# mLSTM head normalisation: mean and variance sums moved from accumulating matmuls to VectorE adds in `rstd`

A Trainium2 kernel in raw Bass, reviewed for correctness before it was run.

## The reference

~~~python
import jax, jax.numpy as jnp
from jax import lax
import numpy as np
D_MODEL = 1024
BATCH = 1
SEQ = 512
DEPTH = 1
CHUNK = 64
EPS = 1e-6
GMLP_BLOCK = 128
GMLP_GROUPS = 4
GMLP_GROUP_DIM = 128
GMLP_WIDTH = GMLP_GROUPS * GMLP_GROUP_DIM
HG_HEADS = 8
HG_DK = 128
HG_DV = D_MODEL // HG_HEADS
HG_WIDTH = HG_HEADS * HG_DK
HG_VWIDTH = HG_HEADS * HG_DV
N_BRANCH = 2
D_FF = 4 * D_MODEL
IN_SPLITS = (GMLP_WIDTH, GMLP_WIDTH, HG_WIDTH, HG_WIDTH, HG_VWIDTH, HG_VWIDTH, D_MODEL, D_MODEL)
IN_COLS = sum(IN_SPLITS)
def rmsnorm(x, g):
    xf = x.astype(jnp.float32)
    y = xf * lax.rsqrt(jnp.mean(xf * xf, axis=-1, keepdims=True) + EPS)
    return (y * g.astype(jnp.float32)).astype(x.dtype)
def layernorm(x, g, b):
    xf = x.astype(jnp.float32)
    mu = jnp.mean(xf, axis=-1, keepdims=True)
    xc = xf - mu
    y = xc * lax.rsqrt(jnp.mean(xc * xc, axis=-1, keepdims=True) + EPS)
    return (y * g.astype(jnp.float32) + b.astype(jnp.float32)).astype(x.dtype)
def chunk_causal_mask(n):
    c = jnp.arange(n) // CHUNK
    return c[None, :] <= c[:, None]
def gmlp_branch(zu, zv, ln_g, ln_b, w_s, b_s):
    B, S, _ = zu.shape
    nb = S // GMLP_BLOCK
    u = jax.nn.gelu(zu, approximate=False)
    v = layernorm(jax.nn.gelu(zv, approximate=False), ln_g, ln_b)
    v = v.reshape(B, nb, GMLP_BLOCK, GMLP_GROUPS, GMLP_GROUP_DIM)
    w = jnp.where(chunk_causal_mask(GMLP_BLOCK)[None], w_s, 0).astype(v.dtype)
    mixed = jnp.einsum('gqp,bnpgc->bnqgc', w, v) + b_s.T.astype(v.dtype)[None, None, :, :, None]
    return u * mixed.reshape(B, S, GMLP_WIDTH)
def hgrn2_lower_bounds(lb_param):
    p = jax.nn.softmax(lb_param.astype(jnp.float32), axis=0)
    return jnp.cumsum(p, axis=0) - p[0]
def hgrn2_chunkwise(q, k, v, log_f):
    B, S, H, DK = q.shape
    DV = v.shape[-1]
    nc = S // CHUNK
    def to_chunks(t):
        return t.reshape(B, nc, CHUNK, H, t.shape[-1]).transpose(1, 0, 3, 2, 4)
    tri = jnp.tril(jnp.ones((CHUNK, CHUNK), dtype=bool))[:, :, None]
    def step(state, inp):
        qb, kb, vb, gb = inp
        cum = jnp.cumsum(gb, axis=2)
        o_inter = jnp.einsum('bhtk,bhkv->bhtv', qb * jnp.exp(cum), state)
        rel = cum[:, :, :, None, :] - cum[:, :, None, :, :]
        decay = jnp.exp(jnp.where(tri, rel, -jnp.inf))
        scores = jnp.einsum('bhtk,bhsk,bhtsk->bhts', qb, kb, decay)
        o_intra = jnp.einsum('bhts,bhsv->bhtv', scores, vb)
        last = cum[:, :, -1:, :]
        k_dec = kb * jnp.exp(last - cum)
        state = state * jnp.exp(last[:, :, 0, :])[..., None] + jnp.einsum('bhsk,bhsv->bhkv', k_dec, vb)
        return state, o_inter + o_intra
    state0 = jnp.zeros((B, H, DK, DV), jnp.float32)
    _, out = lax.scan(step, state0, (to_chunks(q), to_chunks(k), to_chunks(v), to_chunks(log_f)))
    return out.transpose(1, 0, 3, 2, 4).reshape(B, S, H, DV)
def hgrn2_branch(zq, zf, zi, zo, lb, layer_idx, norm_g):
    B, S, _ = zq.shape
    dt = zq.dtype
    zf32 = zf.astype(jnp.float32)
    if layer_idx == 0:
        log_f = jax.nn.log_sigmoid(zf32)
        k = jax.nn.sigmoid(-zf32)
    else:
        f = lb[None, None, :] + (1.0 - lb[None, None, :]) * jax.nn.sigmoid(zf32)
        log_f = jnp.log(f)
        k = 1.0 - f
    q = jax.nn.silu(zq.astype(jnp.float32))
    heads = lambda t, d: t.reshape(B, S, HG_HEADS, d)
    o = hgrn2_chunkwise(heads(q, HG_DK), heads(k, HG_DK),
                        heads(zi.astype(jnp.float32), HG_DV), heads(log_f, HG_DK))
    o = rmsnorm(o, norm_g) * jax.nn.silu(heads(zo.astype(jnp.float32), HG_DV))
    return o.reshape(B, S, HG_VWIDTH).astype(dt)
def first_inputs(seed: int = 0) -> dict:
    key = jax.random.key(seed)
    ks = jax.random.split(key, 16)
    n = jax.random.normal
    f32 = jnp.float32
    return {
        "x": n(ks[0], (BATCH, SEQ, D_MODEL), f32),
        "w_in": n(ks[1], (DEPTH, D_MODEL, IN_COLS), f32) * D_MODEL ** -0.5,
        "gmlp_ln_g": 1.0 + 0.05 * n(ks[2], (DEPTH, GMLP_WIDTH), f32),
        "gmlp_ln_b": 0.02 * n(ks[3], (DEPTH, GMLP_WIDTH), f32),
        "gmlp_ws": n(ks[4], (DEPTH, GMLP_GROUPS, GMLP_BLOCK, GMLP_BLOCK), f32) * GMLP_BLOCK ** -0.5,
        "gmlp_bs": 1.0 + 0.05 * n(ks[5], (DEPTH, GMLP_GROUPS, GMLP_BLOCK), f32),
        "w_up_a": n(ks[6], (DEPTH, GMLP_WIDTH, D_MODEL), f32) * GMLP_WIDTH ** -0.5,
        "hg_lb": 0.5 * n(ks[7], (DEPTH, HG_WIDTH), f32),
        "hg_norm_g": 1.0 + 0.05 * n(ks[8], (DEPTH, HG_DV), f32),
        "w_up_b": n(ks[9], (DEPTH, HG_VWIDTH, D_MODEL), f32) * HG_VWIDTH ** -0.5,
        "w_out": n(ks[10], (DEPTH, D_MODEL, D_MODEL), f32) * D_MODEL ** -0.5,
        "norm_mix": 1.0 + 0.05 * n(ks[11], (DEPTH, D_MODEL), f32),
        "norm_ffn": 1.0 + 0.05 * n(ks[12], (DEPTH, D_MODEL), f32),
        "w_ff1": n(ks[13], (DEPTH, D_MODEL, D_FF), f32) * D_MODEL ** -0.5,
        "w_ff2": n(ks[14], (DEPTH, D_FF, D_MODEL), f32) * (0.5 * D_FF ** -0.5),
        "final_norm": 1.0 + 0.05 * n(ks[15], (D_MODEL,), f32),
    }
def first_block(x, w_in, gmlp_ln_g, gmlp_ln_b, gmlp_ws, gmlp_bs, w_up_a, hg_lb, hg_norm_g,
              w_up_b, w_out, norm_mix, norm_ffn, w_ff1, w_ff2, final_norm):
    split_points = [int(s) for s in np.cumsum(IN_SPLITS)[:-1]]
    lower_bounds = hgrn2_lower_bounds(hg_lb)
    for l in range(DEPTH):
        h = rmsnorm(x, norm_mix[l])
        proj = h @ w_in[l]
        zu, zv, zq, zf, zi, zo, g_a, g_b = jnp.split(proj, split_points, axis=-1)
        y_a = gmlp_branch(zu, zv, gmlp_ln_g[l], gmlp_ln_b[l], gmlp_ws[l], gmlp_bs[l]) @ w_up_a[l]
        y_b = hgrn2_branch(zq, zf, zi, zo, lower_bounds[l], l, hg_norm_g[l]) @ w_up_b[l]
        mix = jax.nn.sigmoid(g_a) * y_a + jax.nn.sigmoid(g_b) * y_b
        x = x + mix @ w_out[l]
        h = rmsnorm(x, norm_ffn[l])
        x = x + jnp.square(jax.nn.relu(h @ w_ff1[l])) @ w_ff2[l]
    return rmsnorm(x, final_norm)
DEPTH_2 = 2
N_MIXERS = 2
CONV_K = 4
M_INNER = 2 * D_MODEL
M_HEADS = 4
M_DV = M_INNER // M_HEADS
M_DK = M_DV // 2
M_CHUNK = 64
R_WIDTH = 3 * D_MODEL // 2
R_BLOCKS = 8
R_BS = R_WIDTH // R_BLOCKS
LRU_C = 8.0
N_A = (DEPTH_2 + 1) // 2
N_B = DEPTH_2 // 2
def rmsnorm_2(x, g):
    xf = x.astype(jnp.float32)
    y = xf * lax.rsqrt(jnp.mean(xf * xf, axis=-1, keepdims=True) + EPS)
    return (y * g.astype(jnp.float32)).astype(x.dtype)
def causal_dwconv(x, w, b):
    s = x.shape[1]
    xp = jnp.pad(x, ((0, 0), (CONV_K - 1, 0), (0, 0)))
    y = b + xp[:, 0:s] * w[0]
    for j in range(1, CONV_K):
        y = y + xp[:, j:j + s] * w[j]
    return y
def mlstm_chunkwise(q, k, v, log_i, log_f):
    b, h, s, dk = q.shape
    dv = v.shape[-1]
    L = M_CHUNK
    nc = s // L
    def to_chunks(t):
        t = t.reshape((b, h, nc, L) + t.shape[3:])
        return jnp.moveaxis(t, 2, 0)
    qc, kc, vc, ic, fc = (to_chunks(t) for t in (q, k, v, log_i, log_f))
    causal = jnp.tril(jnp.ones((L, L), dtype=bool))
    def step(carry, inp):
        C, n, m = carry
        qb, kb, vb, ib, fb = inp
        F = jnp.cumsum(fb, axis=-1)
        D = F[..., :, None] - F[..., None, :] + ib[..., None, :]
        D = jnp.where(causal, D, -jnp.inf)
        m_t = jnp.maximum(F + m[..., None], jnp.max(D, axis=-1))
        decay = jnp.exp(F + m[..., None] - m_t)
        W = jnp.exp(D - m_t[..., None])
        Sm = jnp.einsum('bhtk,bhsk->bhts', qb, kb) * W
        num = (decay[..., None] * jnp.einsum('bhtk,bhkv->bhtv', qb, C)
               + jnp.einsum('bhts,bhsv->bhtv', Sm, vb))
        den = decay * jnp.einsum('bhtk,bhk->bht', qb, n) + jnp.sum(Sm, axis=-1)
        hb = num / jnp.maximum(jnp.abs(den), jnp.exp(-m_t))[..., None]
        w_last = W[..., -1, :]
        d_last = decay[..., -1]
        C_new = d_last[..., None, None] * C + jnp.einsum('bhs,bhsk,bhsv->bhkv', w_last, kb, vb)
        n_new = d_last[..., None] * n + jnp.einsum('bhs,bhsk->bhk', w_last, kb)
        return (C_new, n_new, m_t[..., -1]), hb
    init = (jnp.zeros((b, h, dk, dv), jnp.float32),
            jnp.zeros((b, h, dk), jnp.float32),
            jnp.zeros((b, h), jnp.float32))
    _, hs = lax.scan(step, init, (qc, kc, vc, ic, fc))
    return jnp.moveaxis(hs, 0, 2).reshape(b, h, s, dv)
def mlstm_mixer(u, w_in, conv_w, conv_b, w_q, w_k, w_v, b_i, b_f, norm_w, skip, w_out):
    bsz, s, _ = u.shape
    proj = u @ w_in
    xm, z, o_pre, i_pre, f_pre = jnp.split(
        proj, [M_INNER, 2 * M_INNER, 3 * M_INNER, 3 * M_INNER + M_HEADS], axis=-1)
    xc = jax.nn.silu(causal_dwconv(xm, conv_w, conv_b))
    xch = xc.reshape(bsz, s, M_HEADS, M_DV)
    xmh = xm.reshape(bsz, s, M_HEADS, M_DV)
    q = jnp.einsum('bshd,hde->bhse', xch, w_q).astype(jnp.float32) * (M_DK ** -0.5)
    k = jnp.einsum('bshd,hde->bhse', xch, w_k).astype(jnp.float32)
    v = jnp.einsum('bshd,hde->bhse', xmh, w_v).astype(jnp.float32)
    log_i = jnp.transpose((i_pre + b_i).astype(jnp.float32), (0, 2, 1))
    log_f = jnp.transpose(jax.nn.log_sigmoid((f_pre + b_f).astype(jnp.float32)), (0, 2, 1))
    h_tilde = jnp.transpose(mlstm_chunkwise(q, k, v, log_i, log_f), (0, 2, 1, 3))
    o = jax.nn.sigmoid(o_pre.astype(jnp.float32)).reshape(bsz, s, M_HEADS, M_DV)
    hh = o * h_tilde
    mu = jnp.mean(hh, axis=-1, keepdims=True)
    var = jnp.mean(jnp.square(hh - mu), axis=-1, keepdims=True)
    hn = ((hh - mu) * lax.rsqrt(var + EPS)).reshape(bsz, s, M_INNER)
    hn = (hn * norm_w.astype(jnp.float32)).astype(u.dtype)
    y = (hn + skip * xc) * jax.nn.silu(z)
    return y @ w_out
def linear_scan(a, bt):
    def step(hc, ab):
        a_t, b_t = ab
        hc = a_t * hc + b_t
        return hc, hc
    h0 = jnp.zeros((a.shape[0], a.shape[2]), jnp.float32)
    _, hs = lax.scan(step, h0, (jnp.moveaxis(a, 1, 0), jnp.moveaxis(bt, 1, 0)))
    return jnp.moveaxis(hs, 0, 1)
def rglru_mixer(u, w_in, conv_w, conv_b, w_a, b_a, w_x, b_x, lam, w_out):
    bsz, s, _ = u.shape
    proj = u @ w_in
    xr, g = jnp.split(proj, [R_WIDTH], axis=-1)
    xc = causal_dwconv(xr, conv_w, conv_b)
    xb = xc.reshape(bsz, s, R_BLOCKS, R_BS)
    r = jax.nn.sigmoid(jnp.einsum('bsnc,ncd->bsnd', xb, w_a).reshape(bsz, s, R_WIDTH) + b_a)
    ig = jax.nn.sigmoid(jnp.einsum('bsnc,ncd->bsnd', xb, w_x).reshape(bsz, s, R_WIDTH) + b_x)
    log_a = -LRU_C * r.astype(jnp.float32) * jax.nn.softplus(-lam.astype(jnp.float32))
    a = jnp.exp(log_a)
    bt = jnp.sqrt(-jnp.expm1(2.0 * log_a)) * (ig * xc).astype(jnp.float32)
    hs = linear_scan(a, bt).astype(u.dtype)
    y = hs * jax.nn.silu(g)
    return y @ w_out
def second_inputs(seed: int = 0) -> dict:
    key = jax.random.key(seed)
    ks = iter(jax.random.split(key, 32))
    nrm = lambda shape, scale: jax.random.normal(next(ks), shape, jnp.float32) * scale
    i_w = 3 * M_INNER + 2 * M_HEADS
    lam_u = jax.random.uniform(next(ks), (N_B, R_WIDTH), jnp.float32, 0.9, 0.999)
    sig = lam_u ** (1.0 / LRU_C)
    b_f = jnp.broadcast_to(jnp.linspace(3.0, 6.0, M_HEADS, dtype=jnp.float32), (N_A, M_HEADS))
    return {
        "x": nrm((BATCH, SEQ, D_MODEL), 1.0),
        "ln_g": 1.0 + nrm((DEPTH_2, D_MODEL), 0.05),
        "final_g": 1.0 + nrm((D_MODEL,), 0.05),
        "m_w_in": nrm((N_A, D_MODEL, i_w), D_MODEL ** -0.5),
        "m_conv_w": nrm((N_A, CONV_K, M_INNER), CONV_K ** -0.5),
        "m_conv_b": nrm((N_A, M_INNER), 0.02),
        "m_w_q": nrm((N_A, M_HEADS, M_DV, M_DK), M_DV ** -0.5),
        "m_w_k": nrm((N_A, M_HEADS, M_DV, M_DK), M_DV ** -0.5),
        "m_w_v": nrm((N_A, M_HEADS, M_DV, M_DV), M_DV ** -0.5),
        "m_b_i": nrm((N_A, M_HEADS), 0.1),
        "m_b_f": b_f + nrm((N_A, M_HEADS), 0.1),
        "m_norm_w": 1.0 + nrm((N_A, M_INNER), 0.05),
        "m_skip": 1.0 + nrm((N_A, M_INNER), 0.05),
        "m_w_out": nrm((N_A, M_INNER, D_MODEL), M_INNER ** -0.5),
        "r_w_in": nrm((N_B, D_MODEL, 2 * R_WIDTH), D_MODEL ** -0.5),
        "r_conv_w": nrm((N_B, CONV_K, R_WIDTH), CONV_K ** -0.5),
        "r_conv_b": nrm((N_B, R_WIDTH), 0.02),
        "r_w_a": nrm((N_B, R_BLOCKS, R_BS, R_BS), R_BS ** -0.5),
        "r_b_a": nrm((N_B, R_WIDTH), 0.02),
        "r_w_x": nrm((N_B, R_BLOCKS, R_BS, R_BS), R_BS ** -0.5),
        "r_b_x": nrm((N_B, R_WIDTH), 0.02),
        "r_lam": jnp.log(sig / (1.0 - sig)),
        "r_w_out": nrm((N_B, R_WIDTH, D_MODEL), R_WIDTH ** -0.5),
    }
def second_block(x, ln_g, final_g, m_w_in, m_conv_w, m_conv_b, m_w_q, m_w_k, m_w_v, m_b_i, m_b_f,
              m_norm_w, m_skip, m_w_out, r_w_in, r_conv_w, r_conv_b, r_w_a, r_b_a, r_w_x, r_b_x,
              r_lam, r_w_out):
    for layer in range(DEPTH_2):
        u = rmsnorm_2(x, ln_g[layer])
        j = layer // N_MIXERS
        if layer % N_MIXERS == 0:
            y = mlstm_mixer(u, m_w_in[j], m_conv_w[j], m_conv_b[j], m_w_q[j], m_w_k[j], m_w_v[j],
                            m_b_i[j], m_b_f[j], m_norm_w[j], m_skip[j], m_w_out[j])
        else:
            y = rglru_mixer(u, r_w_in[j], r_conv_w[j], r_conv_b[j], r_w_a[j], r_b_a[j],
                            r_w_x[j], r_b_x[j], r_lam[j], r_w_out[j])
        x = x + y
    return rmsnorm_2(x, final_g)
def setup_inputs(seed=0):
    out = dict(first_inputs(seed))
    for name, value in second_inputs(seed + 1).items():
        if name != "x":
            out[name + "_2"] = value
    return out
def reference(
    x, w_in, gmlp_ln_g, gmlp_ln_b, gmlp_ws, gmlp_bs, w_up_a, hg_lb, hg_norm_g, w_up_b, w_out,
    norm_mix, norm_ffn, w_ff1, w_ff2, final_norm, ln_g_2, final_g_2, m_w_in_2, m_conv_w_2,
    m_conv_b_2, m_w_q_2, m_w_k_2, m_w_v_2, m_b_i_2, m_b_f_2, m_norm_w_2, m_skip_2, m_w_out_2,
    r_w_in_2, r_conv_w_2, r_conv_b_2, r_w_a_2, r_b_a_2, r_w_x_2, r_b_x_2, r_lam_2, r_w_out_2,
):
    x = first_block(
        x, w_in, gmlp_ln_g, gmlp_ln_b, gmlp_ws, gmlp_bs, w_up_a, hg_lb, hg_norm_g, w_up_b,
        w_out, norm_mix, norm_ffn, w_ff1, w_ff2, final_norm,
    )
    return second_block(
        x, ln_g_2, final_g_2, m_w_in_2, m_conv_w_2, m_conv_b_2, m_w_q_2, m_w_k_2, m_w_v_2,
        m_b_i_2, m_b_f_2, m_norm_w_2, m_skip_2, m_w_out_2, r_w_in_2, r_conv_w_2, r_conv_b_2,
        r_w_a_2, r_b_a_2, r_w_x_2, r_b_x_2, r_lam_2, r_w_out_2,
    )
_drawn_inputs = setup_inputs
def setup_inputs(seed=0):
    import zlib
    import numpy as np
    out = dict(_drawn_inputs(seed))
    spreads = {}
    factors = {'gmlp_ln_g': 2.756,
     'gmlp_ln_b': 7.13,
     'm_b_i_2': 64.0,
     'm_skip_2': 3.602,
     'r_b_a_2': 49.057,
     'r_b_x_2': 24.757,
     'gmlp_bs': 2.86,
     'hg_norm_g': 3.04,
     'm_norm_w_2': 3.03}
    for name, (base, spread) in spreads.items():
        noise = np.random.default_rng([zlib.crc32(name.encode()), seed]).standard_normal(out[name].shape)
        drawn = base * np.exp(spread * noise) if base else spread * noise
        out[name] = __import__('jax').numpy.asarray(drawn.astype(out[name].dtype))
    for name, factor in factors.items():
        out[name] = (out[name] * factor).astype(out[name].dtype)
    return out
~~~

## The kernel before

This version passed the check below.

Parts that the change does not touch are left out, as marked.

~~~python
from contextlib import ExitStack
import concourse.bass as bass
from concourse import mybir
F32 = mybir.dt.float32
F32R = mybir.dt.float32r
U8 = mybir.dt.uint8
ALU = mybir.AluOpType
ACT = mybir.ActivationFunctionType
P = 128
S = 512
NT = S // P
D = 1024
DT = D // P
EPS = 1e-6
RING = 4
PANEL = 8 * P
CHUNK = 64
NCH = S // CHUNK
GG = 4
HH = 8
LEVELS = [1, 2, 4, 8, 16, 32, 64, 128, 256]
NMASK = 8
M_BANK = [4, 5, 5, 6, 6, 7, 7, 4]
M_AT = [0, 0, 256, 0, 256, 0, 256, 0]
M_FREED = {0: 1, 2: 1, 4: 1, 6: 2, 7: 2}
M_TURNS = NMASK + NMASK - len(M_FREED)
MH = 4
MT = 4
MQ = 2
RG = 4
RT = 3
RW = 1536
G_P, G_T = 0, 0
H_P, H_T, H_N = 8, 8, 4
U_P, U_T, U_N = 40, 40, 8
O_P, O_T = 72, 72
F_P, F_T, F_N = 80, 80, 16
M_P, M_NP, M_T, M_NT = 144, 20, 144, 32
R_P, R_NP, R_T, R_NT = 224, 10, 272, 20
N_PANELS = 264
# ... lines 41 to 55 left out
M_AP, M_AB, M_BP, M_BT, M_DP, M_DT = plan_mlstm()
AUX_G = {4: 4, 5: 3, 6: 3, 7: 3}
AUX_H = {4: 6, 5: 5, 6: 5, 7: 5}
H_AUX = {4: 3, 5: 2, 6: 2, 7: 3}
AUX_N1 = {b: AUX_H[b] + HH * H_AUX[b] for b in H_AUX}
AUX_N2 = {**AUX_N1, 4: AUX_N1[4] + 1}
AUX_MP = {**AUX_N2, 4: AUX_N2[4] + 2}
AUX_M = {4: AUX_MP[4], 5: AUX_MP[5] + 1, 6: AUX_MP[6] + 1, 7: AUX_MP[7] + 1}
M_AUX = {4: 2, 5: 3, 6: 2, 7: 1}
AUX_N3 = {b: AUX_M[b] + MH * M_AUX[b] for b in AUX_M}
AUX_N4 = {**AUX_N3, 4: AUX_N3[4] + 1}
AUX_E = {**AUX_N4, 4: AUX_N4[4] + 1}
NORM_AUX = [3, AUX_N1[4], AUX_N2[4], AUX_N2[4] + 1, AUX_N3[4], AUX_N4[4]]
ROWS = {}
# ... lines 70 to 82 left out
SHEET_ROWS = [max(at + n for s, at, n in ROWS.values() if s == sheet) for sheet in range(3)]
# ... lines 84 to 109 left out
def two_blocks(nc, A, out, stop=None):
    ctx = ExitStack()
    with ctx:
        def sem(name):
            return ctx.enter_context(nc.semaphore(name))
# ... lines 115 to 151 left out
        K = 1024
# ... lines 153 to 157 left out
        H_AT = 48 * K
# ... lines 159 to 200 left out
        PAD = 4
# ... lines 202 to 214 left out
        ww = sb("ww", [P, 2, S], F32, a)
        og = sb("og", [P, MT, S], F32, a)
        zs = sb("zs", [P, MT, S], F32, a)
        over = [at_qkv]
# ... lines 219 to 223 left out
        assert over[0] <= at_st + 4 * (1280 + 2 * S)
        enm, den, nr = hf[:, 1, :], hf[:, 0, :], sq[:, 0, :]
        bcol = sb("bcol", [P, NT, MH], F32, a)
        wg = sb("wg", [P, DT, 8], F32, a)
# ... lines 228 to 266 left out
        bank = [ctx.enter_context(nc.psum_tensor(f"bank{b}", [P, S], F32)) for b in range(8)]
# ... lines 268 to 323 left out
        fr_made = sem("fr_made")
        ff_made = sem("ff_made")
        fhi_made = sem("fhi_made")
        f_made = sem("f_made")
        gates_loaded = sem("gates_loaded")
        gates_hi = sem("gates_hi")
        gates_split = sem("gates_split")
        gates_done = sem("gates_done")
        g8_made = sem("g8_made")
        gf_done = sem("gf_done")
        gpre_made = sem("gpre_made")
        gsoft_made = sem("gsoft_made")
        gb_made = sem("gb_made")
        b_turned = sem("b_turned")
        bcol_made = sem("bcol_made")
        den_used = sem("den_used")
        t_made = sem("t_made")
        m_cast = sem("m_cast")
        enm_made = sem("enm_made")
        r_cast = sem("r_cast")
        arg_made = sem("arg_made")
        w_made = sem("w_made")
        xmhi_made = sem("xmhi_made")
        xm_made = sem("xm_made")
        conv_made = sem("conv_made")
        xc_made = sem("xc_made")
        xchi_made = sem("xchi_made")
        xcs_made = sem("xcs_made")
        scores_done = sem("scores_done")
        st_made = sem("st_made")
        den_done = sem("den_done")
        num_done = sem("num_done")
        absden_made = sem("absden_made")
        hh_made = sem("hh_made")
        mean_done = sem("mean_done")
        hc_made = sem("hc_made")
        msq_made = sem("msq_made")
        var_done = sem("var_done")
        mrs_made = sem("mrs_made")
        y_made = sem("y_made")
        yhi_made = sem("yhi_made")
        ys_made = sem("ys_made")
        c8_made = sem("c8_made")
        gw_zero = sem("gw_zero")
        gw_loaded = sem("gw_loaded")
        gw_hi_made = sem("gw_hi_made")
        gw_split = sem("gw_split")
        gw_used = sem("gw_used")
        rchi_made = sem("rchi_made")
        rcs_made = sem("rcs_made")
        ra_made = sem("ra_made")
        rroot_in = sem("rroot_in")
        rroot = sem("rroot")
        ry_made = sem("ry_made")
        ryhi_made = sem("ryhi_made")
        rys_made = sem("rys_made")
        yf_made = sem("yf_made")
        y_turned = sem("y_turned")
        ytok_act = sem("ytok_act")
        ytok_dve = sem("ytok_dve")
        stored = sem("stored")
        block = ctx.enter_context(nc.Block())
        def panel_loaded(eng, p, i=0, per=0):
            eng.wait_ge(raw_full[p % RING], 16 * (p // RING + 1) + i * (16 * (per // RING)))
        def panel_split(eng, p, i=0, per=0):
            eng.wait_ge(lo_ready[p % RING], p // RING + 1 + i * (per // RING))
        def tile_full(eng, p, i=0, per=0):
# ... lines 391 to 400 left out
        def _(sp):
# ... lines 402 to 409 left out
            def load(p, src, kt, width, i=0, per=0):
                if p >= RING:
                    sp.wait_ge(lo_ready[p % RING], p // RING + i * (per // RING))
                    sp.sem_inc(sp_turn, 1)
                dst = raw[:, p % RING, 0:kt * width].rearrange("p (k c) -> p k c", c=width)
                sp.dma_start(dst, src.rearrange("(k p) c -> p k c", p=P)).then_inc(raw_full[p % RING], 16)
# ... lines 416 to 498 left out
        def _(pool):
            steps = Steps(pool, pool_steps)
            pool.memset(raw[:], 0.0).then_inc(raw_zero, 1)
            pool.memset(ones[:], 1.0)
            pool.memset(ones_m[:], 1.0 / S)
            steps.link(pool.memset(keep[:], 1.0))
            steps.link(pool.memset(keep[:].rearrange("p (c s) -> p c s", s=CHUNK)[:, :, 0:1], 0.0))
# ... lines 506 to 531 left out
        def _(pe):
# ... lines 533 to 598 left out
            def head_scores(i):
# ... lines 600 to 606 left out
                for m in range(NMASK):
# ... lines 608 to 615 left out
                    for n in range(NT):
# ... lines 617 to 620 left out
                        else:
                            h = LEVELS[m - 1]
                            right = qk[:, m - 1, c].rearrange("p (b two t) -> p b two t", two=2, t=h)[:, :, 1, :]
                            dst = bank[b][:, at + n * 64:at + n * 64 + 64].rearrange("p (b t) -> p b t", t=h)
                            mm = pe.matmul(dst, qk[:, m - 1, c], right, start=True, stop=True,
                                           skip_group_check=True)
                    mm.then_inc(level_done, 1)
                free(4, 2)
# ... lines 629 to 631 left out
                for dst, src, s0, t0, t1 in ((bank[4][:, 0:128], q128, 0, 128, 256),
                                             (bank[4][:, 384:512], q128, 256, 384, 512),
                                             (bank[4][:, 128:384], q256, 0, 256, 512),
                                             (bank[5][:, 0:256], q256, 128, 256, 512)):
                    mm = pe.matmul(dst, src[:, s0:s0 + P], src[:, t0:t1], start=True, stop=True,
                                   skip_group_check=True)
                mm.then_inc(off_done, 1)
            def head_values(i):
# ... lines 640 to 642 left out
                o = bank[6]
                pe.matmul(o[:, 128:512], vT[:, 0, :], so[:, 0:384], start=True, stop=False, skip_group_check=True)
                pe.matmul(o[:, 0:128], vT[:, 0, :], sd[:, 0, :], start=False, stop=False, skip_group_check=True)
                pe.matmul(o[:, 256:512], vT[:, 1, :], so[:, 512:768], start=False, stop=False, skip_group_check=True)
                pe.matmul(o[:, 128:256], vT[:, 1, :], sd[:, 1, :], start=False, stop=False, skip_group_check=True)
                pe.matmul(o[:, 384:512], vT[:, 2, :], so[:, 384:512], start=False, stop=False, skip_group_check=True)
                pe.matmul(o[:, 256:384], vT[:, 2, :], sd[:, 2, :], start=False, stop=False, skip_group_check=True)
                pe.matmul(o[:, 384:512], vT[:, 3, :], sd[:, 3, :], start=False, stop=True,
                          skip_group_check=True).then_inc(av_done, 1)
                pe.wait_ge(hsq_made, i + 1)
                pe.matmul(bank[7][:], ones[:], hsq, start=True, stop=True).then_inc(hss_done, 1)
            head_in(0, 0)
            head_in(0, 1)
# ... lines 656 to 695 left out
            pe.wait_ge(g8_made, 1)
            pe.matmul(bank[6][0:MH, :], ident[0:8, 4:8], g8[:], start=True, stop=True).then_inc(gf_done, 1)
            pe.wait_ge(gb_made, 1)
            for n in range(NT):
# ... lines 700 to 704 left out
            def m_inputs(i):
                for e in range(4):
                    dense(M_AP[i] + e, M_AB[i] + e)
                aux_released(pe, 7, AUX_M[7] + i * M_AUX[7])
                pe.matmul(bank[7][:], sel[:, i, :], mst[:], start=True, stop=True).then_inc(m_cast, 1)
                aux_released(pe, 5, AUX_M[5] + i * M_AUX[5])
                pe.matmul(bank[5][:], sel[:, i, :], rneg, start=True, stop=True).then_inc(r_cast, 1)
                for e in range(4, 8):
                    dense(M_AP[i] + e, M_AB[i] + e)
            def m_attend(i):
# ... lines 715 to 720 left out
                for z in range(2):
# ... lines 722 to 725 left out
                    for n in range(NT):
# ... lines 727 to 730 left out
                        for k in range(MT):
                            wh = w_hi[:, p % RING, k * 256:(k + 1) * 256]
                            wl = w_lo[:, p % RING, k * 256:(k + 1) * 256]
                            pe.matmul(dst, xm_hi[:, k, c], wh, start=(k == 0), stop=False, skip_group_check=True)
                            pe.matmul(dst, xm_hi[:, k, c], wl, start=False, stop=False, skip_group_check=True)
                            mm = pe.matmul(dst, xm_lo[:, k, c], wh, start=False, stop=(k == MT - 1),
                                           skip_group_check=True)
                    mm.then_inc(panel_done[p % RING], 1)
                    if z == 0:
# ... lines 740 to 742 left out
                        free(4, 0)
                        free(5, 1)
                        free(6, 0)
                        for n in range(NT):
                            b, at = score_bank(n)
                            width = S - n * P
                            for e in range(MQ):
                                mm = pe.matmul(b[:, at:at + width], mk[:, e, n * P:(n + 1) * P],
                                               mq[:, e, n * P:S], start=(e == 0 and n != 3), stop=(e == MQ - 1),
                                               skip_group_check=True)
                            mm.then_inc(scores_done, 1)
                place_st = [0, 512, 896, 1152]
                free(4, 1)
                for n in range(NT):
                    pe.wait_ge(st_made, i * NT + (n + 1))
                    w = S - n * P
                    mm = pe.matmul(bank[4][:, n * P:S], ones[:], st[:, place_st[n]:place_st[n] + w],
                                   start=(n == 0), stop=(n == NT - 1), skip_group_check=True)
                mm.then_inc(den_done, 1)
                for d in range(MT):
                    t = t0 + 8 + d
                    bank_ready(t)
                    if d == 0:
                        for n in range(NT):
                            tile_taken(pe, t0 + 4 + n)
                    for n in range(NT):
                        w = S - n * P
                        mm = pe.matmul(bank[t % RING][:, n * P:S], mv[:, n, d * P:(d + 1) * P],
                                       st[:, place_st[n]:place_st[n] + w], start=(n == 0), stop=(n == NT - 1),
                                       skip_group_check=True)
                    mm.then_inc(num_done, 1)
                dense(p0 + 4, t0 + 12)
                free(5, 2)
                for d in range(MT):
                    pe.wait_ge(hh_made, i * MT + (d + 1))
                    mm = pe.matmul(bank[5][:], ones_m[:], og[:, d, :], start=(d == 0), stop=(d == MT - 1))
                mm.then_inc(mean_done, 1)
                dense(p0 + 5, t0 + 13)
                free(6, 1)
                for d in range(MT):
                    pe.wait_ge(msq_made, i * MT + (d + 1))
                    mm = pe.matmul(bank[6][:], ones_m[:], sq[:, d % 2, :], start=(d == 0), stop=(d == MT - 1))
                    mm.then_inc(var_done, 1)
                dense(p0 + 6, t0 + 14)
                dense(p0 + 7, t0 + 15)
            def m_output(i):
                for e in range(4):
                    dense(M_DP[i] + e, M_DT[i] + 2 * e, hi=my_hi, lo=my_lo, kt=4, width=2,
                          need=(lambda k: pe.wait_ge(ys_made, i * MT + (k + 1))) if e == 0 else None)
            m_inputs(0)
            for i in range(MH):
                m_attend(i)
                if i + 1 < MH:
                    m_inputs(i + 1)
                m_output(i)
            norm_sums(4)
            for i in range(RG):
                p0, t0 = R_P + i * R_NP, R_T + i * R_NT
                for e in range(4):
                    dense(p0 + e, t0 + e, need=normed(3) if i == 0 and e == 0 else None)
                pe.wait_ge(gw_split, 2 * (i + 1))
                pe.wait_ge(rcs_made, RT * (i + 1))
                for z in range(2):
                    for o, blocks in enumerate([[(0, 0), (1, 1)], [(2, 0), (3, 1), (4, 2)], [(5, 1), (6, 2)]]):
                        t = t0 + 4 + z * RT + o
                        bank_ready(t)
                        dst = bank[t % RING][:]
                        for n, (wb, k) in enumerate(blocks):
                            pe.matmul(dst, gw_hi[:, z, wb, :], rc_hi[:, k, :], start=(n == 0), stop=False)
                            pe.matmul(dst, gw_hi[:, z, wb, :], rc_lo[:, k, :], start=False, stop=False)
                            mm = pe.matmul(dst, gw_lo[:, z, wb, :], rc_hi[:, k, :], start=False,
                                           stop=(n == len(blocks) - 1))
                        mm.then_inc(gw_used, 1)
                dense(p0 + 4, t0 + 10)
                dense(p0 + 5, t0 + 11)
                for e in range(4):
# ... lines 819 to 833 left out
        def _(act):
# ... lines 835 to 843 left out
            def square_x(n, ready):
                for j in range(DT):
                    ready(j)
                    if j >= 2 or n:
                        act.wait_ge(sq_used, DT * n + j - 1 if j >= 2 else DT * n)
                    act.activation(sq[:, j % 2, :], xT[:, j, :], ACT.Square).then_inc(sq_made, 1)
                act.wait_ge(sq_used, DT * (n + 1))
                act.activation(rstd[:], bank[4][:], ACT.Ln, bias=eps, scale=1.0 / D).then_inc(aux_free[4], 1)
                act.wait_ge(aux_free[4], NORM_AUX[n] + 1)
                act.activation(rstd[:], rstd[:], ACT.Exp, scale=-0.5).then_inc(rstd_made, 1)
            def norm_upper(n):
                for j in range(DT):
# ... lines 856 to 911 left out
            def head_off(i):
# ... lines 913 to 916 left out
                act.wait_ge(aux_free[5], AUX_H[5] + 2 + i * H_AUX[5])
                act.sem_inc(so_made, 1)
            def head_square(i):
                act.wait_ge(av_done, i + 1)
# ... lines 921 to 1000 left out
            act.wait_ge(aux_free[5], AUX_MP[5] + 1)
            act.sem_inc(g8_made, 1)
            link(act.activation(gi[:], g8[0:MH, :], ACT.Identity, bias=gbias[:, 0:1]))
            act.wait_ge(gf_done, 1)
# ... lines 1005 to 1021 left out
            def m_y(i):
                act.wait_ge(num_done, (i + 1) * MT)
                for d in range(MT):
                    act.wait_ge(y_made, i * MT + (d + 1))
                    act.activation(my_hi[:, d, :], og[:, d, :], ACT.Copy).then_inc(yhi_made, 1)
            def m_inputs(i):
                if i == 0:
# ... lines 1029 to 1045 left out
                for c in range(MT):
                    follow(M_AP[i] + 4 + c)
                    t = M_AB[i] + 4 + c
                    act.activation(og[:, c, :], bank[t % RING][:], ACT.Sigmoid).then_inc(taken[t % RING], 1)
            def m_attend(i):
                p0, t0 = M_BP[i], M_BT[i]
                for z, dst in ((0, mq), (1, mk)):
                    follow(p0 + z)
                    for e in range(MQ):
                        t = t0 + 2 * z + e
                        act.activation(dst[:, e, :], bank[t % RING][:], ACT.Copy,
                                       scale=1.0 / 16 if z == 0 else 1.0).then_inc(taken[t % RING], 1)
                for n in range(NT):
                    if n >= 2:
                        act.wait_ge(st_made, i * NT + (n - 1))
                    act.wait_ge(arg_made, i * NT + (n + 1))
                    link(act.activation(ww[:, n % 2, n * P:(n + 1) * P], ww[:, n % 2, n * P:(n + 1) * P], ACT.Exp))
                    if n < NT - 1:
                        act.activation(ww[:, n % 2, (n + 1) * P:S], nr[:, (n + 1) * P:S], ACT.Exp,
                                       bias=bcol[:, n, i:i + 1]).then_inc(w_made, 1)
                    else:
                        act.sem_inc(w_made, 1)
                follow(p0 + 2)
                follow(p0 + 3)
                for n in range(NT):
                    t = t0 + 4 + n
                    act.activation(mv[:, n, :], bank[t % RING][:], ACT.Copy).then_inc(taken[t % RING], 1)
                act.wait_ge(den_done, i + 1)
                act.activation(den, bank[4][:], ACT.Abs).then_inc(aux_free[4], 1)
                def gate(c):
                    follow(p0 + 4 + c)
                    t = t0 + 12 + c
                    act.activation(zs[:, c, :], bank[t % RING][:], ACT.Silu).then_inc(taken[t % RING], 1)
                gate(0)
                for d in range(MT):
                    act.wait_ge(hc_made, i * MT + (d + 1))
                    if d >= 2:
                        act.wait_ge(var_done, i * MT + (d - 1))
                    if d == 1:
                        gate(1)
                    act.activation(sq[:, d % 2, :], og[:, d, :], ACT.Square).then_inc(msq_made, 1)
                act.wait_ge(var_done, (i + 1) * MT)
                act.activation(rstd[:], bank[6][:], ACT.Ln, bias=eps).then_inc(aux_free[6], 1)
                act.wait_ge(aux_free[6], AUX_M[6] + 2 + i * 2)
                act.activation(rstd[:], rstd[:], ACT.Exp, scale=-0.5).then_inc(mrs_made, 1)
                gate(2)
                gate(3)
            m_inputs(0)
            for i in range(MH):
                m_attend(i)
                if i + 1 < MH:
                    m_inputs(i + 1)
                else:
                    m_y(i)
                for e in range(4):
                    follow(M_DP[i] + e)
            square_x(4, lambda j: tile_taken(act, M_T + 3 * M_NT + 24 + j))
            norm_upper(3)
            lam = cols[:, 0, ROWS["r_lam_2"][1]:ROWS["r_lam_2"][1] + 12]
            link(act.activation(ctmp[:], lam, ACT.Abs))
            link(act.activation(ctmp[:], ctmp[:], ACT.Exp, scale=-1.0))
            link(act.activation(ctmp[:], ctmp[:], ACT.Ln, bias=1.0))
            act.sem_inc(c8_made, 1)
            for i in range(RG):
                p0, t0 = R_P + i * R_NP, R_T + i * R_NT
                act.wait_ge(gw_loaded, 256 * (i + 1))
                if i:
                    act.wait_ge(gw_used, 6 * i)
                for z in range(2):
                    act.activation(gw_hi[:, z].rearrange("p b c -> p (b c)"),
                                   gw[:, z].rearrange("p b c -> p (b c)"), ACT.Copy).then_inc(gw_hi_made, 1)
                for c in range(RT):
                    tile_full(act, p0 + c)
                    upper(p0 + c + 4)
                    act.activation(xr[:, c, PAD:], bank[(t0 + c) % RING][:], ACT.Copy)\
# ... lines 1121 to 1156 left out
            for u in range(2 * NT):
                n, half = u // 2, u % 2
                if half == 0:
                    act.wait_ge(y_turned, u + 1)
                    act.activation(ytok[:, n, 0:512], bank[4 + u % 4][:], ACT.Copy).then_inc(aux_free[4 + u % 4], 1)
                    act.wait_ge(aux_free[4 + u % 4], AUX_E[4 + u % 4] + u // 4 + 1)
                    act.sem_inc(ytok_act, 1)
        @block.vector
        def _(dve):
# ... lines 1166 to 1170 left out
            def norm_apply(n, name, j0=0, norm=None):
# ... lines 1172 to 1176 left out
                for j in range(DT):
                    if j >= 2:
                        lower(j - 2)
                        dve.wait_ge(h_made, DT * n + j - 1)
                    dve.scalar_tensor_tensor(hf[:, j % 2, :], xT[:, j, :], col(name, j0 + j), rstd[:],
                                             ALU.mult, ALU.mult).then_inc(hf_made, 1)
                lower(DT - 2)
# ... lines 1184 to 1197 left out
            for j in range(DT):
                dve.wait_ge(turned, 5 + j)
                dve.tensor_copy(xT[:, j, :], bank[4 + j % 4][:]).then_inc(aux_free[4 + j % 4], 1)
                dve.wait_ge(aux_free[4 + j % 4], 2 + j // 4)
                dve.sem_inc(x_made, 1)
            norm_apply(0, "norm_mix")
            for n in range(NT):
                dve.wait_ge(gv_turned, n + 1)
                link(dve.bn_stats(bn[:, n, 0:6], bank[4 + n][:]))
                link(dve.bn_aggr(bn[:, n, 6:8], bn[:, n, 0:6]))
            dve.sem_inc(var_made, 1)
            dve.wait_ge(rs_made, 1)
            dve.wait_ge(g_loaded, 64)
            for n in range(NT):
# ... lines 1212 to 1214 left out
                link(dve.tensor_tensor(vn[:, n, :], vn[:, n, :], lng[:], ALU.mult))
                dve.tensor_tensor(vn[:, n, :], vn[:, n, :], lnb[:], ALU.add).then_inc(vn_made, 1)
            for g in range(GG):
                dve.wait_ge(mixed, g + 1)
# ... lines 1219 to 1221 left out
                dve.tensor_tensor(view, bank[4 + g][:].rearrange("p (n q) -> p n q", q=P),
                                  bsb[:, g:g + 1, :].to_broadcast([P, NT, P]), ALU.add).then_inc(aux_free[4 + g], 1)
                dve.wait_ge(aux_free[4 + g], AUX_G[4 + g] + 2)
                tile_taken(dve, G_T + 4 + g)
# ... lines 1226 to 1355 left out
            def ups(i):
                for e in range(2):
                    for z in range(2):
# ... lines 1359 to 1365 left out
                        tile_taken(dve, U_T + n + 1, i, U_N)
                    dve.tensor_tensor(gated[:, 0, :], gated[:, 0, :], gated[:, 1, :], ALU.add).then_inc(mixf_made, 1)
                    j = i * 2 + e
                    dve.wait_ge(mixhi_made, i * 2 + (e + 1))
                    pick = lambda t: t[:, bass.ds(j, 1), :].rearrange("p a s -> p (a s)")
                    dve.tensor_tensor(pick(mix_lo), gated[:, 0, :], pick(mix_hi).bitcast(F32),
                                      ALU.subtract).then_inc(mix_made, 1)
            dve.sem_inc(mix_made, 1)
            steps.loop(DT // 2, 0, ups)
            def add_x(j, p, t, i=0, per_p=0, per_t=0):
                tile_full(dve, p, i, per_p)
                dve.tensor_tensor(xT[:, j, :], xT[:, j, :], bank[t % RING][:], ALU.add).then_inc(taken[t % RING], 1)
            for j in range(DT):
                add_x(j, O_P + j, O_T + j)
# ... lines 1380 to 1393 left out
            for j in range(DT):
                dve.scalar_tensor_tensor(xT[:, j, :], xT[:, j, :], col("final_norm", j), rstd[:], ALU.mult,
                                         ALU.mult).then_inc(x_normed, 1)
            dve.wait_ge(gates_hi, 1)
# ... lines 1398 to 1401 left out
            link(dve.scalar_tensor_tensor(gf[:], gf[:], 0.0, gt[:], ALU.min, ALU.subtract))
            link(dve.tensor_tensor_scan(gF[:], gone[:], gf[:], 0.0, ALU.mult, ALU.add))
            link(dve.tensor_tensor(gb[:], gi[:], gF[:], ALU.subtract))
            dve.sem_inc(gb_made, 1)
            link(dve.tensor_tensor_scan(gr[:], gb[:], gb[:], 0.0, ALU.max, ALU.max))
            link(dve.tensor_tensor(mst[:], gr[:], gF[:], ALU.add))
            link(dve.tensor_scalar(rneg, gr[:], -1.0, None, ALU.mult))
            dve.wait_ge(b_turned, 1)
# ... lines 1410 to 1416 left out
            def lower_y(i, d):
                dve.wait_ge(yhi_made, i * MT + (d + 1))
                dve.tensor_tensor(my_lo[:, d, :], og[:, d, :], my_hi[:, d, :].bitcast(F32),
                                  ALU.subtract).then_inc(ys_made, 1)
            def m_inputs(i):
                for c in range(MT):
# ... lines 1423 to 1427 left out
                    link(dve.tensor_scalar(xc[:, c, :], xm[:, c, 1:1 + S], tap(0), col("m_conv_b_2", f),
                                           ALU.mult, ALU.add))
                    for j in (1, 2):
                        link(dve.scalar_tensor_tensor(xc[:, c, :], xm[:, c, 1 + j:1 + j + S], tap(j),
                                                      xc[:, c, :], ALU.mult, ALU.add))
                    dve.scalar_tensor_tensor(xc[:, c, :], xm[:, c, 4:4 + S], tap(3),
                                             xc[:, c, :], ALU.mult, ALU.add).then_inc(conv_made, 1)
                    if c >= 1:
                        lower_xc(i, c - 1)
                tile_taken(dve, M_AB[i] + MT - 1)
                dve.sem_inc(xm_made, MT)
                lower_xc(i, MT - 1)
            def m_attend(i):
# ... lines 1441 to 1444 left out
                sbank = [(4, 0), (5, 0), (6, 0), (6, 256)]
                def argument(n):
                    if n >= 2:
                        dve.wait_ge(st_made, i * NT + (n - 1))
                    dve.scalar_tensor_tensor(ww[:, n % 2, n * P:(n + 1) * P], nr[:, n * P:(n + 1) * P],
                                             bcol[:, n, i:i + 1], cap[:], ALU.add, ALU.min).then_inc(arg_made, 1)
                argument(0)
                argument(1)
                for n in range(NT):
                    b, at_ = sbank[n]
                    w = S - n * P
                    dve.wait_ge(w_made, i * NT + (n + 1))
                    dve.wait_ge(scores_done, i * NT + (n + 1 if n < 2 else NT))
                    dve.tensor_tensor(st[:, place_st[n]:place_st[n] + w], ww[:, n % 2, n * P:S],
                                      bank[b][:, at_:at_ + w], ALU.mult).then_inc(st_made, 1)
                    if n + 2 < NT:
                        argument(n + 2)
                dve.wait_ge(st_made, (i + 1) * NT)
                for b in (4, 5, 6):
                    dve.sem_inc(aux_free[b], 1)
                dve.wait_ge(aux_free[4], AUX_M[4] + 2 + i * 2)
                link(dve.tensor_tensor(den, den, enm, ALU.max))
                link(dve.reciprocal(den, den))
                for d in range(MT):
                    tile_taken(dve, M_AB[i] + 4 + d)
                    dve.tensor_tensor(og[:, d, :], og[:, d, :], den, ALU.mult).then_inc(den_used, 1)
                for d in range(MT):
                    t = t0 + 8 + d
                    dve.wait_ge(num_done, i * MT + (d + 1))
                    dve.wait_ge(den_used, i * MT + (d + 1))
                    dve.tensor_tensor(og[:, d, :], bank[t % RING][:], og[:, d, :], ALU.mult)\
                       .then_inc(taken[t % RING], 1)
                    tile_taken(dve, t)
                    dve.sem_inc(hh_made, 1)
                def skip(d):
                    tile_taken(dve, t0 + 12 + d)
                    dve.scalar_tensor_tensor(skz[:, d, :], xc[:, d, :], col("m_skip_2", i * MT + d), zs[:, d, :],
                                             ALU.mult, ALU.mult)
                def weigh(d):
                    dve.wait_ge(msq_made, i * MT + (d + 1))
                    dve.scalar_tensor_tensor(og[:, d, :], og[:, d, :], col("m_norm_w_2", i * MT + d), zs[:, d, :],
                                             ALU.mult, ALU.mult).then_inc(t_made, 1)
                skip(0)
                dve.wait_ge(mean_done, i + 1)
                for d in range(MT):
                    dve.tensor_tensor(og[:, d, :], og[:, d, :], bank[5][:], ALU.subtract).then_inc(hc_made, 1)
                dve.wait_ge(hc_made, (i + 1) * MT)
                dve.sem_inc(aux_free[5], 1)
                skip(1)
                weigh(0)
                weigh(1)
                skip(2)
                weigh(2)
                skip(3)
                weigh(3)
                dve.wait_ge(mrs_made, i + 1)
                for d in range(MT):
                    y = og[:, d, :]
                    dve.wait_ge(t_made, i * MT + (d + 1))
                    link(dve.tensor_tensor(y, y, rstd[:], ALU.mult))
                    dve.tensor_tensor(y, y, skz[:, d, :], ALU.add).then_inc(y_made, 1)
                    if d >= 1:
                        lower_y(i, d - 1)
                lower_y(i, MT - 1)
            m_inputs(0)
            for i in range(MH):
                m_attend(i)
                if i + 1 < MH:
                    m_inputs(i + 1)
                for e in range(8):
                    add_x(e, M_DP[i] + e // 2, M_DT[i] + e)
            tile_taken(dve, M_T + 4 * M_NT - 1)
            dve.memset(gw[:], 0.0).then_inc(gw_zero, 1)
            norm_apply(3, "ln_g_2", 8, norm=4)
            lam = cols[:, 0, ROWS["r_lam_2"][1]:ROWS["r_lam_2"][1] + 12]
            dve.wait_ge(c8_made, 1)
            link(dve.scalar_tensor_tensor(ctmp[:], lam, 0.0, ctmp[:], ALU.min, ALU.subtract))
            dve.tensor_scalar(c8[:, 0, :], ctmp[:], 8.0, None, ALU.mult)
            link(dve.tensor_scalar(c8[:, 1, :], ctmp[:], -8.0, None, ALU.mult))
            link(dve.memset(xr[:, :, 0:PAD], 0.0))
            dve.sem_inc(c8_made, 1)
            for i in range(RG):
                p0, t0 = R_P + i * R_NP, R_T + i * R_NT
                for z in range(2):
                    dve.wait_ge(gw_hi_made, 2 * i + z + 1)
                    dve.tensor_tensor(gw_lo[:, z].rearrange("p b c -> p (b c)"),
                                      gw[:, z].rearrange("p b c -> p (b c)"),
                                      gw_hi[:, z].rearrange("p b c -> p (b c)").bitcast(F32),
                                      ALU.subtract).then_inc(gw_split, 1)
# ... lines 1534 to 1537 left out
                for c in range(RT):
# ... lines 1539 to 1541 left out
                    link(dve.tensor_scalar(rc[:, c, :], xr[:, c, 1:1 + S], tap(0), col("r_conv_b_2", f),
                                           ALU.mult, ALU.add))
                    for j in (1, 2):
                        link(dve.scalar_tensor_tensor(rc[:, c, :], xr[:, c, 1 + j:1 + j + S], tap(j), rc[:, c, :],
                                                      ALU.mult, ALU.add))
                    dve.scalar_tensor_tensor(rc[:, c, :], xr[:, c, 4:4 + S], tap(3), rc[:, c, :],
                                             ALU.mult, ALU.add).then_inc(conv_made, 1)
                    if c:
                        lower(c - 1)
                lower(RT - 1)
                for c in range(RT):
                    u = ru[:, c % 2, :]
                    dve.wait_ge(ra_made, i * RT + c + 1)
                    link(dve.tensor_scalar(u, rt[:, c, :], 1.0, None, ALU.add))
                    link(dve.reciprocal(u, u))
                    dve.tensor_tensor(rt[:, c, :], rt[:, c, :], u, ALU.mult).then_inc(rroot_in, 1)
# ... lines 1558 to 1563 left out
                for c in range(RT):
                    dve.wait_ge(rroot, i * RT + c + 1)
                    link(dve.tensor_tensor(ri[:, c, :], ri[:, c, :], rt[:, c, :], ALU.mult))
                    link(dve.tensor_tensor_scan(rh[:, c, :], ra[:, c, :], ri[:, c, :], 0.0, ALU.mult, ALU.add))
                    tile_taken(dve, t0 + 3 if c == 0 else t0 + 9 + c)
                    dve.tensor_tensor(rh[:, c, :], rh[:, c, :], rg[:, c, :], ALU.mult).then_inc(ry_made, 1)
# ... lines 1570 to 1575 left out
            for j in range(DT):
                dve.scalar_tensor_tensor(yf[:, j, :], xT[:, j, :], col("final_g_2", j), rstd[:], ALU.mult,
                                         ALU.mult).then_inc(yf_made, 1)
            for u in range(1, 2 * NT, 2):
                dve.wait_ge(y_turned, u + 1)
                dve.tensor_copy(ytok[:, u // 2, 512:1024], bank[4 + u % 4][:]).then_inc(aux_free[4 + u % 4], 1)
                dve.wait_ge(aux_free[4 + u % 4], AUX_E[4 + u % 4] + u // 4 + 1)
                dve.sem_inc(ytok_dve, 1)
_INS = [
    "x", "w_in", "gmlp_ln_g", "gmlp_ln_b", "gmlp_ws", "gmlp_bs", "w_up_a", "hg_norm_g", "w_up_b", "w_out", "norm_mix",
# ... lines 1586 to 1589 left out
def kernel(**inputs):
# ... lines 1591 to 1595 left out
    for name in _INS:
        a = np.ascontiguousarray(inputs[name])
        arrays[f"in_{name}"] = a
        args[name] = nc.dram_tensor(f"in_{name}", a.shape, mybir.dt.from_np(a.dtype), kind="ExternalInput").ap()
    out = nc.dram_tensor("out", (1, S, D), F32, kind="ExternalOutput").ap()
# ... lines 1601 to 1604 left out
~~~

## The change

For each mLSTM head, the mean and variance were each formed by four accumulating matmuls against `ones_m`. The new version has VectorE add the four `og` slices, and later the four squared slices, into the idle `rstd` buffer, so that TensorE needs only one fp32 matmul per statistic. `hsum_made` and `msq_used` order the partial sums, the matmuls and the reuse of the two `sq` slots. The square sums are interleaved with the existing `skip` and `weigh` work on VectorE.

~~~diff
--- before.py
+++ after.py
@@ -353,9 +353,10 @@
         st_made = sem("st_made")
         den_done = sem("den_done")
         num_done = sem("num_done")
         absden_made = sem("absden_made")
-        hh_made = sem("hh_made")
+        hsum_made = sem("hsum_made")
+        msq_used = sem("msq_used")
         mean_done = sem("mean_done")
         hc_made = sem("hc_made")
         msq_made = sem("msq_made")
         var_done = sem("var_done")
@@ -772,18 +773,14 @@
                                        skip_group_check=True)
                     mm.then_inc(num_done, 1)
                 dense(p0 + 4, t0 + 12)
                 free(5, 2)
-                for d in range(MT):
-                    pe.wait_ge(hh_made, i * MT + (d + 1))
-                    mm = pe.matmul(bank[5][:], ones_m[:], og[:, d, :], start=(d == 0), stop=(d == MT - 1))
-                mm.then_inc(mean_done, 1)
+                pe.wait_ge(hsum_made, (i + 1) * (MT - 1))
+                pe.matmul(bank[5][:], ones_m[:], rstd[:], start=True, stop=True).then_inc(mean_done, 1)
                 dense(p0 + 5, t0 + 13)
                 free(6, 1)
-                for d in range(MT):
-                    pe.wait_ge(msq_made, i * MT + (d + 1))
-                    mm = pe.matmul(bank[6][:], ones_m[:], sq[:, d % 2, :], start=(d == 0), stop=(d == MT - 1))
-                    mm.then_inc(var_done, 1)
+                pe.wait_ge(msq_used, (i + 1) * MT)
+                pe.matmul(bank[6][:], ones_m[:], rstd[:], start=True, stop=True).then_inc(var_done, 1)
                 dense(p0 + 6, t0 + 14)
                 dense(p0 + 7, t0 + 15)
             def m_output(i):
                 for e in range(4):
@@ -1079,13 +1076,13 @@
                 gate(0)
                 for d in range(MT):
                     act.wait_ge(hc_made, i * MT + (d + 1))
                     if d >= 2:
-                        act.wait_ge(var_done, i * MT + (d - 1))
+                        act.wait_ge(msq_used, i * MT + (d - 1))
                     if d == 1:
                         gate(1)
                     act.activation(sq[:, d % 2, :], og[:, d, :], ACT.Square).then_inc(msq_made, 1)
-                act.wait_ge(var_done, (i + 1) * MT)
+                act.wait_ge(var_done, i + 1)
                 act.activation(rstd[:], bank[6][:], ACT.Ln, bias=eps).then_inc(aux_free[6], 1)
                 act.wait_ge(aux_free[6], AUX_M[6] + 2 + i * 2)
                 act.activation(rstd[:], rstd[:], ACT.Exp, scale=-0.5).then_inc(mrs_made, 1)
                 gate(2)
@@ -1474,9 +1471,13 @@
                     dve.wait_ge(den_used, i * MT + (d + 1))
                     dve.tensor_tensor(og[:, d, :], bank[t % RING][:], og[:, d, :], ALU.mult)\
                        .then_inc(taken[t % RING], 1)
                     tile_taken(dve, t)
-                    dve.sem_inc(hh_made, 1)
+                    if d == 1:
+                        dve.tensor_tensor(rstd[:], og[:, 0, :], og[:, 1, :], ALU.add).then_inc(hsum_made, 1)
+                    elif d:
+                        dve.wait_ge(hsum_made, i * (MT - 1) + (d - 1))
+                        dve.tensor_tensor(rstd[:], rstd[:], og[:, d, :], ALU.add).then_inc(hsum_made, 1)
                 def skip(d):
                     tile_taken(dve, t0 + 12 + d)
                     dve.scalar_tensor_tensor(skz[:, d, :], xc[:, d, :], col("m_skip_2", i * MT + d), zs[:, d, :],
                                              ALU.mult, ALU.mult)
@@ -1492,12 +1493,17 @@
                 dve.sem_inc(aux_free[5], 1)
                 skip(1)
                 weigh(0)
                 weigh(1)
+                dve.tensor_tensor(rstd[:], sq[:, 0, :], sq[:, 1, :], ALU.add).then_inc(msq_used, 2)
                 skip(2)
                 weigh(2)
+                dve.wait_ge(msq_used, i * MT + 2)
+                dve.tensor_tensor(rstd[:], rstd[:], sq[:, 0, :], ALU.add).then_inc(msq_used, 1)
                 skip(3)
                 weigh(3)
+                dve.wait_ge(msq_used, i * MT + 3)
+                dve.tensor_tensor(rstd[:], rstd[:], sq[:, 1, :], ALU.add).then_inc(msq_used, 1)
                 dve.wait_ge(mrs_made, i + 1)
                 for d in range(MT):
                     y = og[:, d, :]
                     dve.wait_ge(t_made, i * MT + (d + 1))
~~~

## The check

The check is the build for the chip, then a run in the instruction-level simulator with its race detector on. The run must end, and the outputs must be finite and agree with the reference within bounds. The ways it can end:

A. it passes
B. a data race: two accesses to the same memory (SBUF, PSUM or DRAM) that nothing orders, a PSUM bank conflict among them
C. a semaphore race: a wait that different increments can meet, or an increment or clear that is not ordered with a wait and can change what the wait sees
D. deadlock or hang: instructions wait on each other for ever, whether the build finds the cycle, the simulator stops, or the run times out
E. NaN or inf turns up in an output or on the way
F. wrong values: finite, but they differ from the reference by more than the check allows
G. a read of memory that was never written or still holds another tile's data, or an access out of bounds
H. the build refuses the kernel: no space, an operand or instruction that the hardware rules do not allow, or a check of the builder such as low-precision accumulation
I. the chip stops the program with an error

## The review, before the run

**Mean sum.** VectorE writes `og[:, d, :]`, and `tile_taken(dve, t)` waits for that write before the add reads it. Increments of `hsum_made` per head are d=1, 2, 3. The self-waits `i * (MT - 1) + (d - 1)` are 3i+1 and 3i+2, and TensorE waits for 3(i+1). These counts match. The in-place subtraction on `og` follows `mean_done`, so it comes after every sum.

**`rstd` reuse.**
- The first square sum overwrites the operand of the mean matmul. `dve.wait_ge(mean_done, i + 1)` stands before it, so this is safe.
- ScalarE's `Ln` overwrites the operand of the variance matmul after `var_done`, which is safe.
- The next head's sum follows VectorE's linked reads of `rstd`.
- The `rstd` allocation is not shown. The earlier version already overwrote all of it in every head, so nothing kept across heads can live there.

**`sq` slots.** ScalarE's squares d=2 and d=3 wait for `msq_used` 4i+1 and 4i+2. The first add reads both slots and gives +2. `weigh(0)` and `weigh(1)` have already waited for `msq_made`. Ordering is sound, and so are the later self-waits 4i+2 and 4i+3.

**`var_done`.** It now rises once per head, and its only visible wait is `i + 1`. This is consistent.

**`then_inc(msq_used, 2)`.** The Trainium skill's "Trainium Kernel Development and Optimization" page speaks of compute semaphores incrementing by 1. An increment of 2 on an engine instruction is a small build risk. `sem_inc(xm_made, MT)` shows a larger step only on a sequencer operation.

**Numerics.** Adding four slices and then averaging over partitions is the same sum in fp32. `start=True, stop=True` overwrites the bank.

**Program order across engines: least trusted.** Take head 0 after `mean_done`.

- TensorE runs `dense(p0 + 5, t0 + 13)` and `free(6, 1)`, then stops at `pe.wait_ge(msq_used, (i + 1) * MT)`, which needs 4. Only after this do `dense(p0 + 6, t0 + 14)` and `dense(p0 + 7, t0 + 15)` follow.
- VectorE runs `skip(1)`, `weigh(0)`, `weigh(1)` and the first square sum, so `msq_used` is 2. Next comes `skip(2)`, which opens with `tile_taken(dve, t0 + 12 + d)`, that is tile t0+14. The third and fourth increments of `msq_used` lie behind `skip(2)` and `skip(3)` in the same stream.
- Tile t0+14 is taken by ScalarE in `gate(2)`, which begins with `follow(p0 + 6)` and reads the bank that TensorE's `dense(p0 + 6, t0 + 14)` fills.
- ScalarE does squares d=2 and d=3, since 2 ≥ 1 and 2 ≥ 2. It then stops at `act.wait_ge(var_done, i + 1)`. `gate(2)` comes after that wait, and `var_done` comes from the matmul that TensorE has not issued.

So TensorE waits for `msq_used` = 4 while it stands at 2. VectorE waits for tile t0+14. ScalarE waits for `var_done`. Nothing outside the three can release any of them, and two cycles close through `skip(2)`: one through TensorE's `dense` and one through ScalarE's `gate(2)`.

The old code had no such cycle. The variance matmuls waited only for `msq_made`, which ScalarE could finish without VectorE passing `skip(2)`. `skip(0)` and `skip(1)` remain safe because tiles t0+12 and t0+13 are produced and taken before the variance point.

No unordered access was found before the block in head 0, so the stall should be the first failure.

Chances: A 2%, B 2%, C 1%, D 91%, E 0.5%, F 0.5%, G 0.5%, H 2%, I 0.5%.

Forecast: D

## The result

The version deadlocked.

~~~text
DeadlockException: Deadlock detected!
simulate(): machine quiescent with 20 timeline(s) still parked — deadlock:
  core 0 I-10354: parked on DeviceAcquire { device: Engine { engine: Activation, component: WAIT_STAGE }, role: OTHER, parts: DeviceParts { mask: 65535, mode: 0 } }
  core 0 I-3171: parked on DeviceAcquire { device: Engine { engine: PE, component: WAIT_STAGE }, role: OTHER, parts: DeviceParts { mask: 65535, mode: 0 } }
  core 0 I-3171: parked on SemWait { wait: SyncWait { sync_type: semaphore, id: 208, ant_name: Some("msq_used"), wait_mode: sem_ge_imm, wait_value: Some(4), wait_reg: None }, receive_overhead_ns: 29 }
  core 0 I-3173: parked on DeviceAcquire { device: Engine { engine: PE, component: WAIT_STAGE }, role: OTHER, parts: DeviceParts { mask: 65535, mode: 0 } }
  core 0 I-532: parked on SemWait { wait: SyncWait { sync_type: semaphore, id: 110, ant_name: Some("lo_ready2"), wait_mode: sem_ge_imm, wait_value: Some(41), wait_reg: None }, receive_overhead_ns: 0 }
  core 0 I-7332: parked on SemWait { wait: SyncWait { sync_type: semaphore, id: 212, ant_name: Some("var_done"), wait_mode: sem_ge_imm, wait_value: Some(1), wait_reg: None }, receive_overhead_ns: 8 }
  core 0 I-7334: parked on DeviceAcquire { device: Engine { engine: Activation, component: WAIT_STAGE }, role: OTHER, parts: DeviceParts { mask: 65535, mode: 0 } }
  core 0 I-7337: parked on DeviceAcquire { device: Engine { engine: Activation, component: WAIT_STAGE }, role: OTHER, parts: DeviceParts { mask: 65535, mode: 0 } }
  core 0 I-9182: parked on SemWait { wait: SyncWait { sync_type: semaphore, id: 118, ant_name: Some("taken2"), wait_mode: sem_ge_imm, wait_value: Some(42), wait_reg: None }, receive_overhead_ns: 7 }
  core 0 I-9184: parked on DeviceAcquire { device: Engine { engine: DVE, component: WAIT_STAGE }, role: OTHER, parts: DeviceParts { mask: 65535, mode: 0 } }
  core 0 I-9186: parked on DeviceAcquire { device: Engine { engine: DVE, component: WAIT_STAGE }, role: OTHER, parts: DeviceParts { mask: 65535, mode: 0 } }
  core 0 I-9188: parked on DeviceAcquire { device: Engine { engine: DVE, component: WAIT_STAGE }, role: OTHER, parts: DeviceParts { mask: 65535, mode: 0 } }
  core 0 I-9190: parked on DeviceAcquire { device: Engine { engine: DVE, component: WAIT_STAGE }, role: OTHER, parts: DeviceParts { mask: 65535, mode: 0 } }
  core 0 I-9192: parked on DeviceAcquire { device: Engine { engine: DVE, component: WAIT_STAGE }, role: OTHER, parts: DeviceParts { mask: 65535, mode: 0 } }
[cut]
~~~

## The repair

A later version passed the same check. Against the failing version:

~~~diff
--- before.py
+++ after.py
@@ -1489,26 +1489,26 @@
                 dve.wait_ge(mean_done, i + 1)
                 for d in range(MT):
                     dve.tensor_tensor(og[:, d, :], og[:, d, :], bank[5][:], ALU.subtract).then_inc(hc_made, 1)
                 dve.wait_ge(hc_made, (i + 1) * MT)
                 dve.sem_inc(aux_free[5], 1)
                 skip(1)
                 weigh(0)
                 weigh(1)
                 dve.tensor_tensor(rstd[:], sq[:, 0, :], sq[:, 1, :], ALU.add).then_inc(msq_used, 2)
+                for d in (2, 3):
+                    dve.wait_ge(msq_made, i * MT + (d + 1))
+                    dve.wait_ge(msq_used, i * MT + d)
+                    dve.tensor_tensor(rstd[:], rstd[:], sq[:, d % 2, :], ALU.add).then_inc(msq_used, 1)
                 skip(2)
                 weigh(2)
-                dve.wait_ge(msq_used, i * MT + 2)
-                dve.tensor_tensor(rstd[:], rstd[:], sq[:, 0, :], ALU.add).then_inc(msq_used, 1)
                 skip(3)
                 weigh(3)
-                dve.wait_ge(msq_used, i * MT + 3)
-                dve.tensor_tensor(rstd[:], rstd[:], sq[:, 1, :], ALU.add).then_inc(msq_used, 1)
                 dve.wait_ge(mrs_made, i + 1)
                 for d in range(MT):
                     y = og[:, d, :]
                     dve.wait_ge(t_made, i * MT + (d + 1))
                     link(dve.tensor_tensor(y, y, rstd[:], ALU.mult))
                     dve.tensor_tensor(y, y, skz[:, d, :], ALU.add).then_inc(y_made, 1)
                     if d >= 1:
                         lower_y(i, d - 1)
                 lower_y(i, MT - 1)
~~~

## Why

The fault is the place of two adds in VectorE's stream, set against the order of the TensorE and ScalarE streams. Each stream is given here in code order, within one head.

**TensorE.** After `free(6, 1)` comes `pe.wait_ge(msq_used, (i + 1) * MT)`. The matmul that increments `var_done` follows it, and only then `dense(p0 + 6, t0 + 14)`.

**ScalarE.** After the four squares comes `act.wait_ge(var_done, i + 1)`. The `Ln` and `Exp` on `rstd` follow, and only then `gate(2)`, which marks tile t0+14 taken.

**VectorE.** The first square sum does `.then_inc(msq_used, 2)`. Then come `skip(2)` and `weigh(2)`, then the third increment, then `skip(3)` and `weigh(3)`, then the fourth. `skip(2)` opens with `tile_taken(dve, t0 + 12 + d)`, which is a wait for tile t0+14.

In the first head, `msq_used` reaches 2. That satisfies ScalarE's waits for 1 and 2, so squares d=2 and d=3 are not held back. Then everything stops:

- TensorE stands at `msq_used` ≥ 4. The missing two increments lie behind `skip(2)` in VectorE's stream.
- VectorE stands in `skip(2)`, waiting for the tile that `gate(2)` takes.
- ScalarE stands at `var_done` ≥ 1, before `gate(2)`. The matmul that raises it lies behind TensorE's wait.
- The data for `gate(2)` also comes from TensorE's `dense(p0 + 6, t0 + 14)`, behind the same wait, so a second cycle closes, from `dense` through `gate(2)` and `skip(2)` back to TensorE's wait.

The tool's values fit. `msq_used` with `wait_value: Some(4)` is (0 + 1) * 4. `var_done` with `Some(1)` is 0 + 1. Both put the stall in the first head.

`taken2` with `Some(42)` fits if `tile_taken` waits for t // RING + 1: then t is 41 * 4 + 2 = 166. That is t0+14 if t0 is 152, which is `M_T` = 144 plus eight input tiles. The bodies of `tile_taken` and `plan_mlstm` are left out, so this last step is inference.

The version before had no such cycle. Its variance matmuls waited for `msq_made`, which ScalarE raises, and `var_done` fed the squares directly. No VectorE work behind `skip(2)` was needed.

**The repair** removes both late adds and puts a loop `for d in (2, 3):` directly before `skip(2)`. All four `msq_used` increments now precede the wait for tile t0+14. TensorE can therefore issue the variance matmul and `dense(p0 + 6, t0 + 14)`, ScalarE can reach `gate(2)`, and `skip(2)` can proceed. This breaks both cycles, so it is a cure.

- `dve.wait_ge(msq_made, i * MT + (d + 1))` is new and necessary. Before the move, the waits inside `weigh(2)` and `weigh(3)` ensured that the squares were written before the adds read them.
- `dve.wait_ge(msq_used, i * MT + d)` keeps the old self-waits, 4i+2 and 4i+3, for the in-place sum.
- No line of the repair is unrelated. Nothing changes in TensorE's or ScalarE's streams, nor in the mean sum.

Moving only the first late add would not be enough, because the fourth increment would still lie behind `skip(2)` (not run).

The evidence does not settle which instruction waits on `lo_ready2` ≥ 41. A panel load held up behind the stalled ring would explain it. The list is also cut.

## On a chip

A chip would very probably hang as well, since the three waits can never be met whatever the timing, by the code's own order in each engine's stream. The Trainium skill's "Debugging Trainium Hangs" page lists an unsatisfiable set of semaphore waits as a cause of kernel hangs; no chip run is shown.

## The review in hindsight

The review was right. The deciding step was to read `skip(2)` as a wait and not as arithmetic: "The third and fourth increments of `msq_used` lie behind `skip(2)` and `skip(3)` in the same stream." It also placed `gate(2)` after ScalarE's wait for `var_done`, and `dense(p0 + 6, t0 + 14)` after TensorE's wait for `msq_used`.

Its predicted stopping point, `msq_used` at 2 with 4 wanted and ScalarE held at `var_done`, agrees with the `msq_used` and `var_done` waits in the tool's list, which does not print the value 2 itself. Its suspicion about `then_inc(msq_used, 2)` came to nothing: the failing version reached the simulator, and the repaired version keeps that increment and passed.

## What to carry to other kernels

When a reduction moves from one engine to another, its result gains a new producer, and everything earlier in that producer's stream becomes a precondition. List the waits that stand before each increment, those hidden in helpers such as `skip` included, and check that none of them depends on work that the consumer issues after its own wait. When the repair moves an instruction ahead of a helper, look for a data wait the helper was providing and restate it, as was done here with `msq_made`.
